# A change to a kernel

A Trainium2 kernel in Tile. Each change is traced through the code before it is run; then its result is given, and at the end why.

## The inputs

From the reference program:

~~~python
D_MODEL = 1024
BATCH = 1
SEQ = 512
DEPTH = 1
HEAD_SIZE = 64
D_RWKV = D_MODEL
N_HEADS_RWKV = D_RWKV // HEAD_SIZE
DECAY_RANK = 64
AAA_RANK = 64
GATE_RANK = 128
VRES_RANK = 32
D_CONV = D_MODEL
CONV_WIDTH = 31
D_FF = 4 * D_MODEL
RMS_EPS = 1e-6
LN_EPS = 1e-5
GN_EPS = 64e-5
N_SHIFT = 3 * D_RWKV + DECAY_RANK + AAA_RANK + GATE_RANK
N_COLS = N_SHIFT + 2 * D_CONV + D_RWKV + D_CONV
RWKV_SPLITS = [D_RWKV, 2 * D_RWKV, 3 * D_RWKV, 3 * D_RWKV + DECAY_RANK, 3 * D_RWKV + DECAY_RANK + AAA_RANK]
kernel_name = "rwkv7_conformer_gated_hybrid"
_first_inputs = setup_inputs
_narrow_inputs = setup_inputs
~~~

The reference program's inputs, by name, type and shape:

~~~text
x: float32 [1, 512, 1024]
c: float32 [1, 1024]
norm_mix_gain: float32 [1, 1024]
norm_ffn_gain: float32 [1, 1024]
ada_w: float32 [1, 1024, 6144]
ada_b: float32 [1, 6144]
w_in: float32 [1, 1024, 7424]
w_in_vres: float32 [0, 1024, 32]
mu_shift: float32 [1, 3328]
mu_vres: float32 [0, 32]
w0: float32 [1, 1024]
w_decay_up: float32 [1, 64, 1024]
a0: float32 [1, 1024]
w_aaa_up: float32 [1, 64, 1024]
w_gate_up: float32 [1, 128, 1024]
k_k: float32 [1, 1024]
k_a: float32 [1, 1024]
r_k: float32 [1, 16, 64]
gn_gain: float32 [1, 1024]
gn_bias: float32 [1, 1024]
v0: float32 [0, 1024]
w_vres_up: float32 [0, 32, 1024]
conv_w: float32 [1, 31, 1024]
conv_b: float32 [1, 1024]
conv_ln_gain: float32 [1, 1024]
conv_ln_bias: float32 [1, 1024]
w_out: float32 [1, 2048, 1024]
w_ff_in: float32 [1, 1024, 4096]
w_ff_out: float32 [1, 4096, 1024]
final_gain: float32 [1024]
~~~

## The kernel

This version passes the check below. Parts that the changes do not touch are left out, as marked.

~~~python
import math
from contextlib import ExitStack, nullcontext
import concourse.bass as bass
import concourse.tile as tile
from concourse import mybir
from concourse._compat import with_exitstack
F32 = mybir.dt.float32
F32R = mybir.dt.float32r
I32 = mybir.dt.int32
AF = mybir.ActivationFunctionType
ALU = mybir.AluOpType
AX = mybir.AxisListType
PSUM = bass.MemoryType.PSUM
DRAM = bass.MemoryType.DRAM
P = 128
T = 512
D = 1024
KT = D // P
NT = T // P
DFF = 4096
CW = 31
C = 64
NCHK = T // C
N_SHIFT = 3328
LORA = 3072
U1 = 3328
U2 = 4352
GA = 5376
GB = 6400
ECON = math.exp(-0.5)
ORDER = (
    "U1:0v R0 R1:0v I0 U4 R2:0v R3 V0 T1:500 U3 M0 O0 T4 S0:2000 U2:0v I1:100 V1 O1:200 M1 T3:2000 Y0 R4 "
    "R5 G0 T2 U6:100 I2 V2:200 G1 S1:500 T6 U7 Y1 R6 M2 O2 R7 T7 I3:1000 V3:1000 U5 S2:100 O3 Y2 U0:100 "
    "G2 T5:100 M3 T0 N:1000 B7:2000 B6 S3 B0:100 G5:100 B2 G3 B3 Y3 G6 L L G7:0v B4 L:2000 L:200 L:1000 "
    "W:2000 L:1000 L W:1000v B1:0v B5:0v A3:200 W A0 W:100 W:1000 W:0v G4:200v W:1000 W:2000 L:1000 "
    "L:2000 A5:2000 W:500v W:0v A1:1000 W:200 W:1000 W:200v W:100 L:100 W:0v W:500 "
    "W:1000v W:1000v W:500v A2 W A4 W:1000v W:200 W:0v W W:100v W:200 W:200v W:2000 W:0v W:100 W W:200 "
)
WLATE = 9
FLATE = 0
NFQ = 4
BKB = 4
EENG = "p1q22222"
WENG = "vv"
HF2 = (1, 1, 1, 2)
GFI = 0
SPR = 4
LHP = 100
NFF = 4
ACE = "sssssvss"
XTE = "ssss"
HFE = "svsssssv"
XD = 0
DENG = lambda nc: nc.vector
EORD = "a0:500 x0:100 d1 s0:200 w0:200 x1:200 x2 a1:500 d2 s1:50 d3 a2 s2:50 m0:50 w1 x3:50 a3:200 m1:100 s3:50 m2:50 m3"
@with_exitstack
def tile_rwkv7_conformer(
    ctx: ExitStack, tc: tile.TileContext,
    x, c, norm_mix_gain, norm_ffn_gain, ada_w, ada_b, w_in, mu_shift, w0, w_decay_up, a0, w_aaa_up,
    w_gate_up, k_k, k_a, r_k, gn_gain, gn_bias, conv_w, conv_b, conv_ln_gain, conv_ln_bias,
    w_out, w_ff_in, w_ff_out, final_gain, out,
):
    nc = tc.nc
    V, S, G, PE = nc.vector, nc.scalar, nc.gpsimd, nc.tensor
    def row(ap):
        return ap.rearrange("(o n) -> o n", o=1)
    x2d, out2d = x[0], out[0]
    w_in2, ada2 = w_in[0], ada_w[0]
    const = ctx.enter_context(tc.tile_pool(name="const", bufs=1))
    wp = ctx.enter_context(tc.tile_pool(name="wp", bufs=3))
    dram = ctx.enter_context(tc.tile_pool(name="dram", bufs=1, space=DRAM))
    ident = const.tile([P, P], F32, name="ident")
    ones = const.tile([P, P], F32, name="ones")
    blk1 = const.tile([P, P], F32, name="blk1")
    tri = const.tile([P, P], F32, name="tri")
    mask = const.tile([P, P], F32, name="mask")
    G.memset(ident, 0.0)
    G.affine_select(out=ident, in_=ident, compare_op=ALU.not_equal, fill=1.0, base=0,
                    pattern=[[-1, P]], channel_multiplier=1)
    G.memset(ones, 1.0)
    G.memset(blk1, 0.0)
    G.memset(blk1[0:64, 0:64], 1.0)
    G.memset(blk1[64:128, 64:128], 1.0)
    G.affine_select(out=tri, in_=blk1, compare_op=ALU.is_ge, fill=0.0, base=0,
                    pattern=[[1, P]], channel_multiplier=-1)
    for r0 in (0, 64):
        G.affine_select(out=mask[r0:r0 + 64, 0:64], in_=ones[r0:r0 + 64, 0:64], compare_op=ALU.is_gt,
                        fill=0.0, base=0, pattern=[[1, 64]], channel_multiplier=-1)
        G.affine_select(out=mask[r0:r0 + 64, 64:128], in_=ones[r0:r0 + 64, 0:64], compare_op=ALU.is_ge,
                        fill=0.0, base=0, pattern=[[1, 64]], channel_multiplier=-1)
    VEC = {}
    vt = const.tile([P, 106], F32, name="vt")
    ab = const.tile([P, 56], F32, name="ab")
    cw = const.tile([P, CW * KT], F32, name="cw")
    modv = const.tile([P, 4, KT], F32, name="modv")
    modt = [const.tile([P, KT], F32, name=f"modt{i}") for i in range(3)]
    om = const.tile([P, 26], F32, name="om")
    ka1 = const.tile([P, KT], F32, name="ka1")
    kah = const.tile([P, KT], F32, name="kah")
    a0h = const.tile([P, KT], F32, name="a0h")
    kkn = const.tile([P, KT], F32, name="kkn")
    kkh = const.tile([P, KT], F32, name="kkh")
    cact = const.tile([P, KT], F32, name="cact")
    xsum = const.tile([P, NT, 1], F32, name="xsum")
    hp = ctx.enter_context(tc.tile_pool(name="hp", bufs=1))
    hh = hp.tile([P, KT, T], F32R, name="hh")
    hl = hp.tile([P, KT, T], F32R, name="hl")
    def ahead(n):
        return tc.high_priority(offset=n) if n else nullcontext()
    rk_flat = r_k[0].rearrange("h n -> (h n)")
    def rsqrt_small(dst, v, tmp):
        V.tensor_scalar(dst.bitcast(I32), v.bitcast(I32), -0.5, 1597463007.0, op0=ALU.mult, op1=ALU.add)
        for _ in range(3):
            V.tensor_tensor(tmp, dst, dst, op=ALU.mult)
            V.scalar_tensor_tensor(tmp, tmp, -0.5, v, op0=ALU.mult, op1=ALU.mult)
            V.scalar_tensor_tensor(dst, tmp, 1.5, dst, op0=ALU.add, op1=ALU.mult)
    def rstd_rows(dst, ss, scale, epsv, tmp):
        V.tensor_scalar(ss, ss, scale, epsv, op0=ALU.mult, op1=ALU.add)
        rsqrt_small(dst, ss, tmp)
    HK = KT // 2
    def split(raw, shape, nm, eng=None, own=None):
        pool, tag, n = own or (wp, "w", 3)
        th, tl_ = (tag, tag) if tag == "mg" else (tag + "hi", tag + "lo")
        hi = pool.tile(shape, F32R, tag=th, name=f"hi_{nm}", bufs=n)
        lo = pool.tile(shape, F32R, tag=tl_, name=f"lo_{nm}", bufs=n)
        S.copy(hi, raw)
        (eng or V).tensor_tensor(lo, raw, hi.bitcast(F32), op=ALU.subtract)
        return hi, lo
    def wcol(src, c0, nm, eng=None, own=None):
        v = src.rearrange("(g k p) n -> g p k n", p=P, k=HK)
        out_ = []
        for g in range(2):
            raw = wp.tile([P, HK, P], F32, tag="wraw", name=f"raw_{nm}{g}")
            nc.sync.dma_start(out=raw, in_=v[g, :, :, c0:c0 + P])
            out_.append(split(raw, [P, HK, P], f"{nm}{g}", eng, own))
        return out_
    def mm3(ps, w, m):
        for k in range(KT):
            last = mm3k(ps, w, m, k)
        return last
    def mm3k(ps, w, m, k, ts_=slice(0, T), first=None):
        mh, ml = m
        wh, wl = w[k // HK]
        i = k % HK
        first = k == 0 if first is None else first
        PE.matmul(ps[:, ts_], wh[:, i, :], mh[:, k, ts_], start=first, stop=False, skip_group_check=True)
        PE.matmul(ps[:, ts_], wh[:, i, :], ml[:, k, ts_], start=False, stop=False, skip_group_check=True)
        return PE.matmul(ps[:, ts_], wl[:, i, :], mh[:, k, ts_], start=False, stop=(k == KT - 1),
                         skip_group_check=True)
    mgd = [dram.tile([P, T], F32, name=f"mgd{j}") for j in range(2 * KT)]
    bod = [dram.tile([P, T], F32, name=f"bod{j}") for j in range(KT)]
    yad = [dram.tile([P, T], F32, name=f"yad{j}") for j in range(KT)]
    czd = [dram.tile([P, T], F32, name=f"czd{j}") for j in range(KT)]
    cst = const.tile([P, NT, KT, 6], F32, name="cst")
    xq = ctx.enter_context(tc.tile_pool(name="xq", bufs=1))
    def tok_halves(nm):
        return [xq.tile([P, 2, D], F32, tag="RT", name=f"{nm}{i}", bufs=2) for i in range(2)]
    x1, gate, first_ff, tail = [], [], [], {}
    def xrow(tt):
        return x1[tt // 2][:, tt % 2, :]
    ada_rows = ada2.rearrange("(k p) n -> p k n", p=P)
    tpool = {}
    def mod_half(dst, seg, h, eng):
        n, tag = (3, "aacc") if x1 else (1, "w1")
        acc = tpool[0].tile([P, 512], F32, tag=tag, name=f"aacc{seg}{h}", bufs=1)
        for k in range(KT):
            a = tpool[0].tile([P, 512], F32, tag="ar", name=f"ar{seg}{h}{k}", bufs=n)
            nc.sync.dma_start(out=a, in_=ada_rows[:, k, seg * D + 512 * h:seg * D + 512 * h + 512])
            if k == 0:
                eng.tensor_scalar(acc, a, cact[:, 0:1], None, op0=ALU.mult)
            else:
                eng.scalar_tensor_tensor(acc, a, cact[:, k:k + 1], acc, op0=ALU.mult, op1=ALU.add)
        return acc
    def mod_cols(psp, tag, dst, acc, seg, h):
        pm = psp.tile([P, 4], F32, tag=tag, name=f"pmv{seg}{h}")
        for i in range(4):
            PE.matmul(pm[:, i:i + 1], acc[:, i * P:(i + 1) * P], ones[:, 0:1], start=True, stop=True)
        V.tensor_tensor(dst[:, 4 * h:4 * h + 4], pm, ab[:, 8 * seg + 4 * h:8 * seg + 4 * h + 4], op=ALU.add)
    def gate_half(psp, tag, dst, seg, h):
        acc = mod_half(None, seg, h, V)
        pb = psp.tile([P, 512], F32, tag=tag, name=f"pgt{seg}{h}")
        PE.matmul(pb, ones, acc, start=True, stop=True)
        hs = slice(512 * h, 512 * h + 512)
        V.tensor_tensor(dst[:, hs], pb, dst[:, hs], op=ALU.add)
    def wrow(src, r0, h, nm, eng=None, own=None):
        raw = wp.tile([P, 512], F32, tag="wraw", name=f"raw_{nm}")
        nc.sync.dma_start(out=raw, in_=src[r0:r0 + P, h * 512:(h + 1) * 512])
        return split(raw, [P, 512], nm, eng, own)
    pp = ctx.enter_context(tc.tile_pool(name="pp", bufs=1, space=PSUM, reuse_waits="tile"))
    cq = ctx.enter_context(ExitStack())
    pq = cq.enter_context(tc.tile_pool(name="pq", bufs=1, space=PSUM, reuse_waits="tile"))
    early = {}
    lo_eng = [G]
    with tc.tile_pool(name="e1", bufs=1) as e1, tc.tile_pool(name="e2", bufs=2) as e2:
        xt = e1.tile([P, NT, D], F32, name="xt")
        crow = e1.tile([KT, P], F32, name="crow")
        rows = [e1.tile([P, P], F32, name=f"rows{i}") for i in range(4)]
# ... lines 198 to 203 left out
        def load_ada(j):
            for s, o in ((1, D), (0, 0)):
                araw[j, s] = e2.tile([P, KT, 256], F32, tag="araw", name=f"araw{j}{s}", bufs=5)
                nc.sync.dma_start(out=araw[j, s], in_=adv[:, :, o + 256 * j:o + 256 * j + 256])
        load_ada(0)
        nc.sync.dma_start(out=rows[0][0:48, :], in_=ada_b[0].rearrange("(t p) -> t p", p=P))
        nc.sync.dma_start(out=rows[0][48:56, :], in_=norm_mix_gain[0].rearrange("(t p) -> t p", p=P))
        nc.sync.dma_start(out=rows[0][56:128, :], in_=cwr[0:72])
        pt = pq.tile([P, 512], F32, tag="m", name="ptc", bufs=2)
        PE.transpose(pt[:, 0:KT], crow, ident[0:KT, 0:KT])
        sgc = e1.tile([P, KT], F32, name="sgc")
# ... lines 215 to 217 left out
        crep = e1.tile([P, KT, 32], F32, name="crep")
        V.tensor_copy(crep, cact.rearrange("p (k o) -> p k o", o=1).to_broadcast([P, KT, 32]))
        pick = e1.tile([P, 1], F32, name="pick")
        V.tensor_reduce(pick, ident.rearrange("p (g r) -> p g r", r=32)[:, :, 0:1].rearrange("p g r -> p (g r)"),
                        op=ALU.add, axis=AX.X)
        ss = e1.tile([P, NT], F32, name="ss")
        rs = e1.tile([P, NT], F32, name="rs")
        sst = e1.tile([P, NT], F32, name="sst")
        sq = e1.tile([P, D], F32, name="sq")
# ... lines 227 to 229 left out
        drs = e1.tile([P, NT, P], F32, name="drs")
# ... lines 231 to 239 left out
        pt = pq.tile([P, 512], F32, tag="m", name="ptab", bufs=2)
# ... lines 241 to 244 left out
        EARLY = (("lora", LORA, "pp"), ("glo", LORA + P, "pp"), ("k0", D, "o"), ("v0", 2 * D, "y"))
        ew = {n: [None, None] for n, _, _ in EARLY}
        wv = w_in2.rearrange("(g k p) n -> g p k n", p=P, k=HK)
        def load_w(g):
            for n, c0, _ in EARLY:
                raw = e2.tile([P, HK, P], F32, tag="eraw", name=f"raw_{n}{g}", bufs=8)
                nc.sync.dma_start(out=raw, in_=wv[g, :, :, c0:c0 + P])
                ew[n][g] = split(raw, [P, HK, P], f"{n}{g}", G if WENG[g] == "g" else V, (e2, "e", 8))
        for n, _, tag in EARLY:
            early[n] = (pq if tag == "y" else pp).tile([P, T], F32, tag=tag, name=f"ps_{n}",
                                                       bufs=2 if tag == "pp" else 1)
        accs = {}
        def mod_acc(j):
            for s in (1, 0):
                a = araw[j, s]
                how = EENG[2 * j + s]
                if how == "q":
                    both = EENG[2 * j] == EENG[2 * j + 1]
                    n = 512 if both else 256
                    if s == 1 or not both:
                        pr_ = pq.tile([P, n], F32, tag="rs", name=f"prow{s}{j}")
                    o = 256 if both and s == 0 else 0
                    for k in range(KT):
                        g = 32 * (k % 4)
                        PE.matmul(pr_[g:g + 32, o:o + 256], crep[:, k, :], a[:, k, :], start=(k < 4), stop=(k >= 4),
                                  skip_group_check=True)
                    if s == 0 or not both:
                        acc = e2.tile([P, n], F32, tag=f"acq{n}", name=f"acq{s}{j}")
# ... lines 273 to 277 left out
                if how != "p":
                    acc = accs[j, s] = e2.tile([P, 256], F32, tag=f"acc{s}", name=f"acc{s}{j}")
# ... lines 280 to 312 left out
                else:
                    pr_ = pq.tile([1, 256], F32, tag="rs", name=f"prow{s}{j}")
                    for k in range(KT):
                        PE.matmul(pr_, cact[:, k:k + 1], a[:, k, :], start=(k == 0), stop=(k == KT - 1))
                    accs[j, s] = e2.tile([1, 256], F32, tag="arow", name=f"arow{s}{j}")
                    S.copy(accs[j, s], pr_)
        xT = {}
        def x_t(j):
            for k in (2 * j, 2 * j + 1):
                xT[k] = pq.tile([P, 512], F32, tag="m", name=f"ptx{k}", bufs=2)
                for tt in range(NT):
                    if XD:
                        PE.matmul(xT[k][:, tt * P:(tt + 1) * P], xt[:, tt, k * P:(k + 1) * P], drs[:, tt, :],
                                  start=True, stop=True)
                    else:
                        PE.transpose(xT[k][:, tt * P:(tt + 1) * P], xt[:, tt, k * P:(k + 1) * P], ident)
        def stage(j):
            pm = pq.tile([P, 4], F32, tag="q", name=f"pm{j}")
# ... lines 331 to 341 left out
            for k in (2 * j, 2 * j + 1):
                hf = e2.tile([P, T], F32, tag="hf", name=f"hf{k}")
                if HFE[k] == "v":
                    V.tensor_scalar(hf, xT[k], modv[:, 1, k:k + 1], modv[:, 0, k:k + 1], op0=ALU.mult, op1=ALU.add)
                else:
                    S.activation(hf, xT[k], AF.Identity, scale=modv[:, 1, k:k + 1], bias=modv[:, 0, k:k + 1])
                S.copy(hh[:, k, :], hf)
                V.tensor_tensor(hl[:, k, :], hf, hh[:, k, :].bitcast(F32), op=ALU.subtract)
        def early_mm(j):
            for n, _, _ in EARLY:
                for k in (2 * j, 2 * j + 1):
                    mm3k(early[n], ew[n], (hh, hl), k)
        for op in EORD.split():
            op, hp = (op + ":0").split(":")[:2]
            with ahead(int(hp)):
                {"x": x_t, "s": stage, "d": load_ada, "w": load_w, "m": early_mm, "a": mod_acc}[op[0]](int(op[1]))
        r = 0
# ... lines 359 to 367 left out
        for i, (dst, n0) in enumerate(((vt, 106), (cw[:, 72:200], 128), (cw[:, 200:248], 48))):
            pt = pq.tile([P, 512], F32, tag="m", name=f"ptv{i}", bufs=2)
# ... lines 370 to 378 left out
    with ExitStack() as c1:
        lp = c1.enter_context(tc.tile_pool(name="lp", bufs=1, reuse_waits="tile"))
        qp = cq.enter_context(tc.tile_pool(name="qp", bufs=1, reuse_waits="tile"))
        tp = tpool[0] = cq.enter_context(tc.tile_pool(name="tp", bufs=1, reuse_waits="tile"))
        def proj(c0, nm):
            w = wcol(w_in2, c0, nm, lo_eng[0])
            ps = pp.tile([P, T], F32, tag="pp", name=f"ps_{nm}", bufs=2)
            mm3(ps, w, (hh, hl))
            return ps
        def shift(dst, ps, m):
            S.activation(dst, ps, AF.Copy, scale=om[:, m:m + 1])
            V.scalar_tensor_tensor(dst[:, 1:T], ps[:, 0:T - 1], VEC["mu"][:, m:m + 1], dst[:, 1:T],
                                   op0=ALU.mult, op1=ALU.add)
        tl = qp.tile([65, T], F32, name="tl")
        lo2 = qp.tile([P, T], F32, name="lo2")
        sgl = lp.tile([P, T], F32, name="sgl")
# ... lines 395 to 400 left out
        def chunks(t_):
            return t_.rearrange("p (c s) -> p c s", s=C)
        def rkv_pair(j):
            jp = slice(j * P, j * P + P)
            WD = tp.tile([65, P], F32, tag="WD", name=f"WD{j}")
            WA = tp.tile([P, P], F32, tag="WA", name=f"WA{j}")
# ... lines 407 to 409 left out
            sg = tp.tile([P, NT, P], F32, tag="sg", name=f"sg{j}")
            pz = pq.tile([P, NT, P], F32, tag="m", name=f"pzz{j}", bufs=2)
# ... lines 412 to 416 left out
            for n, o in (("k", D), ("v", 2 * D), ("r", 0)):
                ps = early.pop(f"{n}{j}", None)
                ps = proj(o + j * P, f"{n}{j}") if ps is None else ps
                rkv[n] = tp.tile([P, T], F32, tag="t" + n, name=f"t{n}{j}", bufs=dict(k=2, v=4, r=1)[n])
                shift(rkv[n], ps, o // P + j)
            return prep_pair(j, rkv["r"], rkv["k"], rkv["v"], sg, WA)
        def prep_pair(j, rt, kt, vv, sg, WA):
            jc = slice(j, j + 1)
            pl = pq.tile([P, T], F32, tag="m", name=f"pl{j}", bufs=2)
            for tt in range(NT):
                PE.matmul(pl[:, tt * P:(tt + 1) * P], sg[:, tt, :], tri, start=True, stop=True)
            Pt = tp.tile([P, NCHK, 65], F32, tag="Pt", name=f"Pt{j}")
            Pi = tp.tile([P, NCHK, C], F32, tag="Pi", name=f"Pi{j}")
# ... lines 430 to 432 left out
            pa = pq.tile([P, T], F32, tag="m", name=f"pa{j}", bufs=2)
            PE.matmul(pa, WA[64:128, :], lo2[64:128, :], start=True, stop=True)
            at = tp.tile([P, T], F32, tag="sg", name=f"at{j}")
            S.activation(at, pa, AF.Tanh, bias=a0h[:, jc], scale=0.5)
            w1 = tp.tile([P, T], F32, tag="w1", name=f"w1_{j}")
            S.activation(w1, kt, AF.Square, scale=VEC["k_k"][:, jc])
            pn = pq.tile([P, T], F32, tag="m", name=f"pn{j}", bufs=2)
# ... lines 440 to 443 left out
            AR = qp.tile([P, NCHK, P], F32, tag="AR", name=f"AR{j}", bufs=4)
            BK = qp.tile([P, NCHK, P], F32, tag="BK", name=f"BK{j}", bufs=BKB)
# ... lines 446 to 453 left out
            pb = pq.tile([P, T], F32, tag="m", name=f"pb{j}", bufs=2)
            PE.matmul(pb, blk1, rt, start=True, stop=True)
            bo = tp.tile([P, T], F32, tag="w1", name=f"bo{j}")
            V.tensor_tensor(bo, pb, vv, op=ALU.mult)
            nc.sync.dma_start(out=bod[j], in_=bo)
            pc = qp.tile([P, NCHK, 1], F32, tag="pc", name=f"pc{j}", bufs=4)
            G.tensor_copy(pc, Pt[:, :, 64:65])
            return dict(AR=AR, BK=BK, v=vv, pc=pc, j=j)
        def products(q, prs):
            d1 = dram.tile([3, 32, 32, 32], F32, name=f"d1_{q}")
            pcq[q] = qp.tile([C, NCHK, 4, 1], F32, tag="pcq", name=f"pcq{q}", bufs=2)
            for pr, d in enumerate(prs):
                j, AR, BK = d["j"], d["AR"], d["BK"]
                M = qp.tile([P, NCHK, 2, P], F32, tag="M", name=f"M{j}", bufs=4)
                d["M"] = M
                for c4 in range(2):
                    for e in range(2):
                        pA = pq.tile([P, 4, P], F32, tag="m", name=f"pA{j}_{c4}{e}", bufs=2)
# ... lines 472 to 476 left out
                Mf = M.rearrange("p c h n -> p (c h) n")
                for b, (s0, t0) in enumerate(((0, 0), (32, 32), (0, 32))):
                    nc.sync.dma_start(out=d1[b, pr * 16:(pr + 1) * 16].rearrange("h s t -> s h t"),
                                      in_=Mf[s0:s0 + 32, :, t0:t0 + 32])
# ... lines 481 to 485 left out
        def solve(q, d1):
            d2 = dram.tile([2, 32, 32, 32], F32, name=f"d2_{q}")
            U = xq.tile([P, 32, 32], F32, tag="U", name=f"U{q}")
# ... lines 489 to 491 left out
            X = qp.tile([P, 16, 32], F32, tag="X", name=f"X{q}")
            tmp = qp.tile([P, 136], F32, tag="tmp", name=f"tmp{q}")
# ... lines 494 to 508 left out
        def scan_operands(q, prs):
            RV = []
            for c4 in range(2):
                rv = qp.tile([P, 4, 4, C], F32, tag="RV", name=f"RV{q}{c4}", bufs=2)
                RV.append(rv)
                for pr, d in enumerate(prs):
                    j, BK = d["j"], d["BK"]
                    for i in range(4 * c4, 4 * c4 + 4):
                        S.activation(BK[:, i, :], BK[:, i, :], AF.Copy, scale=d["pc"][:, i, :])
                    BT = qp.tile([P, 4, P], F32, tag="BT", name=f"BT{j}{c4}", bufs=4)
                    d["BT", c4] = BT
                    pB = pq.tile([P, 4, P], F32, tag="q", name=f"pB{j}_{c4}")
# ... lines 521 to 523 left out
                    pV = pq.tile([64, 4, P], F32, tag="q", name=f"pV{j}_{c4}")
# ... lines 525 to 529 left out
        def merge_inverses(q, d1, d2):
            RT = xq.tile([P, 32, C], F32, tag="RT", name=f"RT{q}", bufs=2)
            G.memset(RT[96:128, :, 0:32], 0.0)
            W = xq.tile([P, 4, 8, 32], F32, tag="U", name=f"W{q}")
            lay, grp = "h i t -> i h t", "(g x) i t -> g i x t"
            for g in range(4):
                gs = slice(32 * g, 32 * g + 32)
                for m, src in enumerate((d1[2], d2[0], d2[1])):
                    nc.sync.dma_start(out=W[gs, m], in_=src[8 * g:8 * g + 8].rearrange(lay))
            nc.sync.dma_start(out=RT[64:96, :, 0:32], in_=d2[0].rearrange(lay))
            nc.sync.dma_start(out=RT[96:128, :, 32:64], in_=d2[1].rearrange(lay))
            V.transpose(W[:, 3].rearrange("p x t -> p (x t)"), W[:, 1].rearrange("p x t -> p (x t)"))
            for a, b, dst in ((0, 3, 1), (1, 2, None)):
                px = pq.tile([P, 8, 32], F32, tag="q", name=f"px{q}{a}")
# ... lines 544 to 552 left out
        def scan(q, prs, RVs, RT):
            yq = qp.tile([P, NT, 4, C], F32, tag="yq", name=f"yq{q}")
            st = qp.tile([P, NT, 4, 6], F32, tag="st", name=f"st{q}")
            for cc in range(NCHK):
# ... lines 557 to 559 left out
                if cc % 2 == 0:
                    py = pq.tile([P, 4, C], F32, tag="y", name=f"py{q}{cc}")
                yv = py[yo:yo + 64]
                pr_ = pq.tile([P, 4, C], F32, tag="rs", name=f"pr{q}{cc}")[xo:xo + 64]
                for h in range(4):
                    PE.matmul(pr_[:, h, :], prs[h // 2]["M"][lo:P, cc, h % 2, 0:C], RV[lo:P, h, :],
                              start=True, stop=True)
                    if cc:
                        AR = prs[h // 2]["AR"][0:64, cc]
                        PE.matmul(yv[:, h, :], AR[:, 0:C] if h % 2 else AR[:, C:P], RV[0:64, h, :],
                                  start=(h == 0), stop=False, skip_group_check=True)
                Rs = qp.tile([P, 4, C], F32, tag="Rs", name=f"Rs{q}{cc}")
                S.copy(Rs[64:128], pr_)
                if 0 < cc < NCHK - 1:
                    Sd = qp.tile([64, 4, C], F32, tag="Sd", name=f"Sd{q}{cc}")
                    DENG(nc).tensor_tensor(Sd, RV[0:64], pcq[q][:, cc].to_broadcast([64, 4, C]), op=ALU.mult)
                ps_ = pq.tile([P, 4, C], F32, tag="rs", name=f"psa{q}{cc}")[xo:xo + 64]
# ... lines 577 to 580 left out
                if cc < NCHK - 1:
                    pn = pq.tile([P, 4, C], F32, tag="rs", name=f"pn{q}{cc}")[xo:xo + 64]
                for h in range(4):
# ... lines 584 to 586 left out
                    PE.matmul(yv[:, h, :], prs[h // 2]["M"][:, cc, h % 2, C:P], RV[:, h, :],
                              start=(not cc and h == 0), stop=(h == 3), skip_group_check=True)
                if cc < NCHK - 1:
                    nv = RVs[(cc + 1) // 4][0:64, (cc + 1) % 4]
# ... lines 591 to 599 left out
        def group_norm(q, prs, yq, st):
            mv = qp.tile([P, NT * 4, 2], F32, tag="mv", name=f"mv{q}")
            rsd = qp.tile([P, NT * 4, 1], F32, tag="rsd", name=f"rsd{q}")
# ... lines 603 to 605 left out
            rst = qp.tile([P, NT * 4, 1], F32, tag="rst", name=f"rst{q}")
# ... lines 607 to 612 left out
            for pr, d in enumerate(prs):
                j = d["j"]
                pt = pq.tile([P, NT, P], F32, tag="y", name=f"pyt{q}{pr}")
                for tt in range(NT):
                    PE.transpose(pt[:, tt, :], yq[:, tt, 2 * pr:2 * pr + 2, :].rearrange("p h n -> p (h n)"), ident)
                yg = tp.tile([P, T], F32, tag="gy", name=f"yg{j}")
# ... lines 619 to 622 left out
        def conv_tile(j):
            ps2 = proj(U2 + j * P, f"u2_{j}")
            tp = tpool[0]
            gl = tp.tile([P, CW - 1 + T], F32, tag="gl", name=f"gl{j}", bufs=2)
            G.memset(gl[:, 0:CW - 1], 0.0)
            S.activation(gl[:, CW - 1:], ps2, AF.Tanh, scale=0.5)
            ps1 = proj(U1 + j * P, f"u1_{j}")
            V.scalar_tensor_tensor(gl[:, CW - 1:], gl[:, CW - 1:], 1.0, ps1, op0=ALU.add, op1=ALU.mult)
            return gl
        def conv_taps(j, gl):
            cz = tpool[0].tile([P, T], F32, tag="cz", name=f"cz{j}")
            S.activation(cz, gl[:, 0:T], AF.Identity, scale=cw[:, j:j + 1], bias=VEC["conv_b"][:, j:j + 1])
            for w in range(1, CW):
                V.scalar_tensor_tensor(cz, gl[:, w:w + T], cw[:, w * KT + j:w * KT + j + 1], cz,
                                       op0=ALU.mult, op1=ALU.add)
            nc.sync.dma_start(out=czd[j], in_=cz)
            pz = pp.tile([P, NT, P], F32, tag="o", name=f"pz{j}")
            for tt in range(NT):
                PE.transpose(pz[:, tt, :], cz[:, tt * P:(tt + 1) * P], ident)
            for tt in range(NT):
                V.bn_stats(cst[:, tt, j, :], pz[:, tt, :])
        def merged(k, t_, sc):
            if "mh" not in tail:
                nc.sync.dma_start(out=mgd[k], in_=t_)
                spilled.append((k, sc))
            else:
                keep(k, t_, sc)
        def keep(k, t_, sc):
            mh, ml = tail["mh"], tail["ml"]
            for part in (mh, ml):
                part[k] = tail["m2"].tile([P, T], F32R, tag="mg", name=f"m{'hl'[part is ml]}{k}", bufs=4 * KT)
            S.activation(mh[k], t_, AF.Copy, scale=sc)
            V.scalar_tensor_tensor(ml[k], t_, sc, mh[k].bitcast(F32), op0=ALU.mult, op1=ALU.subtract)
            ready.append(k)
        def gate_a(j):
            tp = tpool[0]
            wg = tp.tile([P, P], F32, tag="wg", name=f"wg{j}")
            nc.sync.dma_start(out=wg, in_=w_gate_up[0][:, j * P:(j + 1) * P])
            ps = proj(GA + j * P, f"ga{j}")
            ga = tp.tile([P, T], F32, tag="ga", name=f"gat{j}")
            S.activation(ga, ps, AF.Tanh, scale=0.5)
            pg = pp.tile([P, T], F32, tag="o", name=f"pg{j}")
            PE.matmul(pg, wg, sgl, start=True, stop=True)
            V.scalar_tensor_tensor(ga, ga, 1.0, pg, op0=ALU.add, op1=ALU.mult)
            gy = tp.tile([P, T], F32, tag="gy", name=f"gy{j}")
# ... lines 668 to 670 left out
        def conv_norm():
            cmv = const.tile([P, NT, 2], F32, name="cmv")
            crs = const.tile([P, NT, 1], F32, name="crs")
            for tt in range(NT):
                V.bn_aggr(cmv[:, tt, :], cst[:, tt, :, :])
            crt = const.tile([P, NT, 1], F32, name="crt")
            V.tensor_scalar(cmv[:, :, 1:2], cmv[:, :, 1:2], 1e-5, None, op0=ALU.add)
            rsqrt_small(crs, cmv[:, :, 1:2], crt)
            outs = []
            cn = xq.tile([P, 2, T], F32, tag="U", name="cn")
            for i, src in enumerate((cmv[:, :, 0:1], crs)):
                pb = pp.tile([P, T], F32, tag="o", name=f"pcn{i}")
                for tt in range(NT):
                    dg = tpool[0].tile([P, P], F32, tag="cz", name=f"dg{i}{tt}")
                    V.tensor_scalar(dg, ident, src[:, tt, :], None, op0=ALU.mult)
                    PE.matmul(pb[:, tt * P:(tt + 1) * P], ones, dg, start=True, stop=True)
                S.copy(cn[:, i, :], pb)
                outs.append(cn[:, i, :])
            return outs
        def gate_b(j, mean_b, rstd_b):
            tp = tpool[0]
            z = tp.tile([P, T], F32, tag="cz", name=f"z{j}")
            nc.sync.dma_start(out=z, in_=czd[j])
            V.tensor_tensor(z, z, mean_b, op=ALU.subtract)
            V.tensor_tensor(z, z, rstd_b, op=ALU.mult)
            S.activation(z, z, AF.Silu, scale=VEC["ln_gain"][:, j:j + 1], bias=VEC["ln_bias"][:, j:j + 1])
            ps = proj(GB + j * P, f"gb{j}")
            gb = tp.tile([P, T], F32, tag="gl", name=f"gbt{j}", bufs=2)
            S.activation(gb, ps, AF.Tanh, scale=0.5)
            V.scalar_tensor_tensor(z, gb, 1.0, z, op0=ALU.add, op1=ALU.mult)
            merged(KT + j, z, 0.5)
        quarters, scans, pcq = {}, {}, {}
        spilled, ready = [], []
        def enter_tail():
            cq.close()
            m2 = c1.enter_context(tc.tile_pool(name="m2", bufs=1, reuse_waits="tile"))
            p2 = ctx.enter_context(tc.tile_pool(name="p2", bufs=1, space=PSUM, reuse_waits="tile"))
            tail["ct"] = c1.enter_context(ExitStack())
            tpool[0] = tail["ct"].enter_context(tc.tile_pool(name="t2", bufs=1, reuse_waits="tile"))
            tail["m2"], tail["p2"] = m2, p2
            tail["mh"], tail["ml"] = {}, {}
            x1.extend(tok_halves("x1_"))
            gate.append(m2.tile([P, D], F32, tag="gt", name="gate_t"))
            nc.sync.dma_start(out=gate[0], in_=row(ada_b[0][2 * D:3 * D]).partition_broadcast(P))
            for i in range(2):
                nc.sync.dma_start(out=x1[i], in_=x2d.rearrange("(h t p) n -> h p t n", p=P, t=2)[i])
        def reload():
            k, sc = spilled.pop(0)
            t_ = tpool[0].tile([P, T], F32, tag="gy", name=f"mr{k}")
            nc.sync.dma_start(out=t_, in_=mgd[k])
            keep(k, t_, sc)
        wacc, wn = {}, [0, 0]
        def wo_step(h):
            n = wn[h]
            wn[h] += 1
            k = ready[n]
            if n == 0:
                wacc[h] = [tail["p2"].tile([P, 512], F32, tag="acc", name=f"acc_wo{h}{tt}", bufs=4)
                           for tt in range(NT)]
            own = (tail["m2"], "late", 16 - WLATE) if h == 1 and n >= WLATE else None
            wh, wl = wrow(w_out[0], P * k, h, f"wo{h}{n}", lo_eng[0], own)
            if own is None:
                for tt in range(NT):
                    wo_mm(h, n, tt, k, wh, wl)
                    if n == 15:
                        wo_out(h, tt)
                return
            late.append((n, k, wh, wl))
            if n < 15:
                return
            V.scalar_tensor_tensor(modt[2], modt[2], 1.0, VEC["nfg"], op0=ALU.add, op1=ALU.mult)
            tail["ct"].close()
            hpool = c1.enter_context(tc.tile_pool(name="hpool", bufs=2, reuse_waits="tile"))
            def late_mm(tt):
                for n, k, wh, wl in late:
                    wo_mm(h, n, tt, k, wh, wl)
            def ff_part(c0, c1_):
                for i in range(NFF):
                    for k in range(KT):
                        mm3k(first_ff[i], fw[i], (hh, hl), k, slice(c0, c1_), first=(c0 == 0 and k == 0))
            hs = {}
            late_mm(0)
            wo_out(h, 0)
            for tt in range(1, NT):
                late_mm(tt)
                hs[tt - 1] = h2_norm(hpool, tt - 1)
                wo_out(h, tt)
                if tt < NT - 1:
                    h2_tile(hpool, tt - 1, hs[tt - 1])
            fw = [wcol(w_ff_in[0], i * P, f"fi0{i}", G if GFI > i else None, (tail["m2"], "mg", 4 * KT)) for i in range(NFF)]
            first_ff.extend(pp.tile([P, T], F32, tag="pp", name=f"ps_fi0{i}", bufs=2) if i < 2 else
                            tail["p2"].tile([P, T], F32, tag="acc", name=f"ps_fi0{i}", bufs=4) for i in range(NFF))
# ... lines 763 to 767 left out
        def h2_norm(pool, tt):
            if tt % 2:
                xn = pool.tile([P, D], F32, tag="xn", name=f"xn{tt}", bufs=1)
            else:
                xn = xq.tile([P, D], F32, tag="U", name=f"xn{tt}")
            s_ = pool.tile([P, 3], F32, tag="srow", name=f"srow{tt}")
            v = xsum[:, tt, :]
            S.activation(xn[:, 0:512], xrow(tt)[:, 512:D], AF.Square, accum_out=s_[:, 0:1])
            V.scalar_tensor_tensor(v, s_[:, 0:1], 1.0 / D, v, op0=ALU.mult, op1=ALU.add)
            rsqrt_small(s_[:, 2:3], v, s_[:, 1:2])
            V.tensor_scalar(xn, xrow(tt), s_[:, 2:3], None, op0=ALU.mult)
            return xn
        def h2_tile(pool, tt, xn):
            dst = slice(tt * P, (tt + 1) * P)
            for g in range(2):
                if g == 0:
                    pt = tail["p2"].tile([P, 4, P], F32, tag="m", name=f"ph{tt}{g}")
                else:
                    pt = pp.tile([P, 4, P], F32, tag="o", name=f"ph{tt}{g}")
                hf = pool.tile([P, 4, P], F32, tag="hf2", name=f"hf2{tt}{g}")
                for i in range(4):
                    PE.transpose(pt[:, i, :], xn[:, (4 * g + i) * P:(4 * g + i + 1) * P], ident)
                for i in range(4):
# ... lines 791 to 794 left out
                    else:
                        V.tensor_scalar(hf[:, i, :], pt[:, i, :], modt[2][:, k:k + 1], modt[1][:, k:k + 1],
                                        op0=ALU.mult, op1=ALU.add)
                S.copy(hh[:, 4 * g:4 * g + 4, dst], hf)
                V.tensor_tensor(hl[:, 4 * g:4 * g + 4, dst], hf, hh[:, 4 * g:4 * g + 4, dst].bitcast(F32),
                                op=ALU.subtract)
        late = []
        def wo_mm(h, n, tt, k, wh, wl):
            mh, ml = tail["mh"], tail["ml"]
            ts_ = slice(tt * P, (tt + 1) * P)
            PE.matmul(wacc[h][tt], mh[k][:, ts_], wh, start=(n == 0), stop=False)
            PE.matmul(wacc[h][tt], mh[k][:, ts_], wl, start=False, stop=False)
            PE.matmul(wacc[h][tt], ml[k][:, ts_], wh, start=False, stop=(n == 15))
        def wo_out(h, tt):
            hs = slice(512 * h, 512 * h + 512)
            t_ = tail["m2"].tile([P, 512], F32, tag="t1", name=f"t1_wo{h}{tt}", bufs=2)
            V.tensor_tensor(t_, wacc[h][tt], gate[0][:, hs], op=ALU.mult)
            V.tensor_tensor(xrow(tt)[:, hs], xrow(tt)[:, hs], t_, op=ALU.add)
            if h == 0:
                S.activation(t_, xrow(tt)[:, hs], AF.Square, accum_out=xsum[:, tt, :])
                V.tensor_scalar(xsum[:, tt, :], xsum[:, tt, :], 1.0 / D, 1e-6, op0=ALU.mult, op1=ALU.add)
        def step(op):
            k, i = op[0], int(op[1:] or 0)
            if k == "R":
                quarters.setdefault(i // 2, []).append(rkv_pair(i))
            elif k == "I":
                scans[i] = products(i, quarters[i])
            elif k == "V":
                scans[i] = solve(i, scans[i])
            elif k == "O":
                scans["o", i] = scan_operands(i, quarters[i])
            elif k == "M":
                scans[i] = merge_inverses(i, *scans[i])
            elif k == "S":
                RT, RVs = scans[i], scans["o", i]
                scans[i] = scan(i, quarters[i], RVs, RT)
            elif k == "Y":
                group_norm(i, quarters[i], *scans[i])
                if i == 3:
                    enter_tail()
            elif k == "U":
                scans["gl", i] = conv_tile(i)
            elif k == "T":
                conv_taps(i, scans.pop(("gl", i)))
            elif k == "G":
                gate_a(i)
            elif k == "N":
                scans["cn"] = conv_norm()
            elif k == "B":
                gate_b(i, *scans["cn"])
            elif k == "L":
                reload()
            elif k == "A":
                seg, h = 2 + i // 2, i % 2
                if seg == 2:
                    gate_half(tail["p2"], "m", gate[0], seg, h)
                    return
                acc = mod_half(modt[seg - 2], seg, h, V)
                mod_cols(pp, "o", modt[seg - 2], acc, seg, h)
            elif k == "W":
                wo_step(int(wn[0] == 16))
        for op in ORDER.split():
            op, hp = (op + ":0").split(":")[:2]
            lo_eng[0] = V if hp.endswith("v") else G
            with ahead(int(hp.rstrip("v"))):
                step(op)
    p2 = tail["p2"]
    with tc.tile_pool(name="s3", bufs=2, reuse_waits="tile") as s3:
        gate_f = s3.tile([P, D], F32, name="gate_f", bufs=1)
        fgain = s3.tile([P, D], F32, name="fgain", bufs=1)
        tpool[0] = s3
        nc.sync.dma_start(out=gate_f, in_=row(ada_b[0][5 * D:6 * D]).partition_broadcast(P))
        nc.sync.dma_start(out=fgain, in_=row(final_gain).partition_broadcast(P))
        ssum = s3.tile([P, NT, 6], F32, name="ssum", bufs=1)
        def ff_rows(acc, n, k, wh, wl, fh, fl, tt):
            ts_ = slice(tt * P, (tt + 1) * P)
            PE.matmul(acc[tt], fh[:, k, ts_], wh, start=(n == 0), stop=False)
            PE.matmul(acc[tt], fh[:, k, ts_], wl, start=False, stop=False)
            PE.matmul(acc[tt], fl[:, k, ts_], wh, start=False, stop=(n == KT - 1))
        def ff_add(acc, h, tt, nm):
            hs = slice(512 * h, 512 * h + 512)
            t_ = s3.tile([P, 512], F32, tag="t1", name=f"t1_{nm}{h}{tt}")
            V.tensor_tensor(t_, acc[tt], gate_f[:, hs], op=ALU.mult)
            V.tensor_tensor(xrow(tt)[:, hs], xrow(tt)[:, hs], t_, op=ALU.add)
        def square_sum(c0, c1_, tt, i):
            sq = s3.tile([P, 512], F32, tag="f", name=f"sq{c0}{tt}")
            S.activation(sq[:, 0:c1_ - c0], xrow(tt)[:, c0:c1_], AF.Square, accum_out=ssum[:, tt, i:i + 1])
        def finish_first(tt):
            square_sum(0, 512, tt, 0)
            V.tensor_scalar(ssum[:, tt, 3:4], ssum[:, tt, 0:1], 1.0 / D, 1e-6, op0=ALU.mult, op1=ALU.add)
            G.tensor_tensor(xrow(tt)[:, 0:512], xrow(tt)[:, 0:512], fgain[:, 0:512], op=ALU.mult)
        def finish(acc, tt):
            v, r_, t_ = ssum[:, tt, 3:4], ssum[:, tt, 4:5], ssum[:, tt, 5:6]
            for i, c0 in enumerate((512, 768)):
                cs = slice(c0, c0 + 256)
                u = s3.tile([P, 512], F32, tag="t1", name=f"t1_last{tt}{i}")[:, 0:256]
                V.tensor_tensor(u, acc[tt][:, c0 - 512:c0 - 256], gate_f[:, cs], op=ALU.mult)
                V.tensor_tensor(xrow(tt)[:, cs], xrow(tt)[:, cs], u, op=ALU.add)
                square_sum(c0, c0 + 256, tt, 1 + i)
            G.tensor_tensor(xrow(tt)[:, 512:D], xrow(tt)[:, 512:D], fgain[:, 512:D], op=ALU.mult)
            for i in (1, 2):
                V.scalar_tensor_tensor(v, ssum[:, tt, i:i + 1], 1.0 / D, v, op0=ALU.mult, op1=ALU.add)
            rsqrt_small(r_, v, t_)
            S.activation(xrow(tt)[:, 0:512], xrow(tt)[:, 0:512], AF.Copy, scale=r_)
            V.tensor_scalar(xrow(tt)[:, 512:D], xrow(tt)[:, 512:D], r_, None, op0=ALU.mult)
            for h in range(2):
                hs = slice(512 * h, 512 * h + 512)
                nc.sync.dma_start(out=out2d[tt * P:(tt + 1) * P, hs], in_=xrow(tt)[:, hs])
        for fq in range(NFQ):
            fh = s3.tile([P, KT, T], F32R, tag="fh", name=f"fh{fq}")
            fl = s3.tile([P, KT, T], F32R, tag="fl", name=f"fl{fq}")
            for i in range(KT):
                if fq == 0 and i < NFF:
                    ps = first_ff[i]
                else:
                    w = wcol(w_ff_in[0], fq * D + i * P, f"fi{fq}{i}", G if fq == 0 and GFI > i else None)
                    ps = pp.tile([P, T], F32, tag="pp", name=f"ps_fi{fq}{i}", bufs=2)
                    mm_last = mm3(ps, w, (hh, hl))
                f = s3.tile([P, T], F32, tag="f", name=f"f{fq}{i}")
                S.activation(f, ps, AF.Relu)
                V.tensor_tensor(f, f, f, op=ALU.mult)
                S.copy(fh[:, i, :], f)
                V.tensor_tensor(fl[:, i, :], f, fh[:, i, :].bitcast(F32), op=ALU.subtract)
                if fq == 0 and i == max(SPR, NFF):
                    with tc.issue_after(mm_last.ins):
                        for h in range(2):
                            gate_half(p2, "m", gate_f, 5, h)
            last = fq == NFQ - 1
            for h in range(2):
                acc = [p2.tile([P, 512], F32, tag="acc", name=f"acc_fo{fq}{h}{tt}", bufs=4) for tt in range(NT)]
                held = []
                for k in range(KT):
                    own = (s3, "late", KT - FLATE) if last and h == 1 and k >= FLATE else None
                    with ahead(LHP if own else 0):
                        wh, wl = wrow(w_ff_out[0], fq * D + P * k, h, f"fo{fq}{h}{k}", None, own)
                    if own:
                        held.append((k, wh, wl))
                        continue
                    for tt in range(NT):
                        ff_rows(acc, k, k, wh, wl, fh, fl, tt)
                for tt in range(NT):
                    for k, wh, wl in held:
                        ff_rows(acc, k, k, wh, wl, fh, fl, tt)
                    if last and h == 1:
                        finish(acc, tt)
                        continue
                    ff_add(acc, h, tt, f"fo{fq}")
                    if last:
                        finish_first(tt)
_INS = ['x', 'c', 'norm_mix_gain', 'norm_ffn_gain', 'ada_w', 'ada_b', 'w_in', 'mu_shift', 'w0', 'w_decay_up', 'a0', 'w_aaa_up', 'w_gate_up', 'k_k', 'k_a', 'r_k', 'gn_gain', 'gn_bias', 'conv_w', 'conv_b', 'conv_ln_gain', 'conv_ln_bias', 'w_out', 'w_ff_in', 'w_ff_out', 'final_gain']
_OUTS = [((1, 512, 1024), "float32")]
def kernel(**inputs):
    import numpy as _np
    import concourse.bacc as _bacc
    import concourse.tile as _tile
    from concourse import mybir as _mybir
    from concourse.bass_utils import run_bass_kernel_spmd as _run
    nc = _bacc.Bacc("TRN2", target_bir_lowering=False, num_devices=1)
    arrays, args = {}, []
    for name in _INS:
        a = _np.ascontiguousarray(inputs[name])
        arrays[f"in_{name}_dram"] = a
        args.append(nc.dram_tensor(f"in_{name}_dram", a.shape, _mybir.dt.from_np(a.dtype), kind="ExternalInput").ap())
    for i, (shape, dtype) in enumerate(_OUTS):
        dt = _mybir.dt.from_np(_np.dtype(dtype))
        args.append(nc.dram_tensor(f"out_{i}_dram", shape, dt, kind="ExternalOutput").ap())
    with _tile.TileContext(nc) as tc:
        tile_rwkv7_conformer(tc, *args)
    r = _run(nc, [arrays], core_ids=[0])
    return r.results[0]["out_0_dram"]
~~~

## The check

Each version is built for the chip and then run in the instruction-level simulator with its race detector on. The run must end, and the outputs must be finite and agree with the reference within bounds. A version can fail by a data race, a semaphore race, a deadlock, NaN or inf, wrong values, a read of memory that it has not written, or a refusal by the build. The simulator fills memory that was never written with NaN and refuses most reads of bytes that still belong to an earlier tile. Tile gives a tile its slot at its first write; tiles of one tag take their slots in the order in which the code first writes them, while other ready work may be reordered; a deadlock over slots is found when the kernel is built.

## Change 1, to the kernel above

~~~diff
--- before.py
+++ after.py
@@ -33,7 +33,7 @@
     "R5 G0 T2 U6:100 I2 V2:200 G1 S1:500 T6 U7 Y1 R6 M2 O2 R7 T7 I3:1000 V3:1000 U5 S2:100 O3 Y2 U0:100 "
     "G2 T5:100 M3 T0 N:1000 B7:2000 B6 S3 B0:100 G5:100 B2 G3 B3 Y3 G6 L L G7:0v B4 L:2000 L:200 L:1000 "
     "W:2000 L:1000 L W:1000v B1:0v B5:0v A3:200 W A0 W:100 W:1000 W:0v G4:200v W:1000 W:2000 L:1000 "
-    "L:2000 A5:2000 W:500v W:0v A1:1000 W:200 W:1000 W:200v W:100 L:100 W:0v W:500 "
+    "L:2000 A5:2000 W:500v W:0v A7:200 A1:1000 W:200 W:1000 W:200v W:100 A6 L:100 W:0v W:500 "
     "W:1000v W:1000v W:500v A2 W A4 W:1000v W:200 W:0v W W:100v W:200 W:200v W:2000 W:0v W:100 W W:200 "
 )
 WLATE = 9
@@ -105,6 +105,7 @@
     hp = ctx.enter_context(tc.tile_pool(name="hp", bufs=1))
     hh = hp.tile([P, KT, T], F32R, name="hh")
     hl = hp.tile([P, KT, T], F32R, name="hl")
+    gate_ff = hp.tile([P, D], F32, name="gate_f")
     def ahead(n):
         return tc.high_priority(offset=n) if n else nullcontext()
     rk_flat = r_k[0].rearrange("h n -> (h n)")
@@ -711,7 +712,9 @@
             tail["mh"], tail["ml"] = {}, {}
             x1.extend(tok_halves("x1_"))
             gate.append(m2.tile([P, D], F32, tag="gt", name="gate_t"))
-            nc.sync.dma_start(out=gate[0], in_=row(ada_b[0][2 * D:3 * D]).partition_broadcast(P))
+            gate.append(gate_ff)
+            for i, seg in enumerate((2, 5)):
+                nc.sync.dma_start(out=gate[i], in_=row(ada_b[0][seg * D:seg * D + D]).partition_broadcast(P))
             for i in range(2):
                 nc.sync.dma_start(out=x1[i], in_=x2d.rearrange("(h t p) n -> h p t n", p=P, t=2)[i])
         def reload():
@@ -846,8 +849,8 @@
                 reload()
             elif k == "A":
                 seg, h = 2 + i // 2, i % 2
-                if seg == 2:
-                    gate_half(tail["p2"], "m", gate[0], seg, h)
+                if seg in (2, 5):
+                    gate_half(tail["p2"], "m", gate[seg == 5], seg, h)
                     return
                 acc = mod_half(modt[seg - 2], seg, h, V)
                 mod_cols(pp, "o", modt[seg - 2], acc, seg, h)
@@ -860,10 +863,8 @@
                 step(op)
     p2 = tail["p2"]
     with tc.tile_pool(name="s3", bufs=2, reuse_waits="tile") as s3:
-        gate_f = s3.tile([P, D], F32, name="gate_f", bufs=1)
+        gate_f = gate[1]
         fgain = s3.tile([P, D], F32, name="fgain", bufs=1)
-        tpool[0] = s3
-        nc.sync.dma_start(out=gate_f, in_=row(ada_b[0][5 * D:6 * D]).partition_broadcast(P))
         nc.sync.dma_start(out=fgain, in_=row(final_gain).partition_broadcast(P))
         ssum = s3.tile([P, NT, 6], F32, name="ssum", bufs=1)
         def ff_rows(acc, n, k, wh, wl, fh, fl, tt):
@@ -909,16 +910,12 @@
                 else:
                     w = wcol(w_ff_in[0], fq * D + i * P, f"fi{fq}{i}", G if fq == 0 and GFI > i else None)
                     ps = pp.tile([P, T], F32, tag="pp", name=f"ps_fi{fq}{i}", bufs=2)
-                    mm_last = mm3(ps, w, (hh, hl))
+                    mm3(ps, w, (hh, hl))
                 f = s3.tile([P, T], F32, tag="f", name=f"f{fq}{i}")
                 S.activation(f, ps, AF.Relu)
                 V.tensor_tensor(f, f, f, op=ALU.mult)
                 S.copy(fh[:, i, :], f)
                 V.tensor_tensor(fl[:, i, :], f, fh[:, i, :].bitcast(F32), op=ALU.subtract)
-                if fq == 0 and i == max(SPR, NFF):
-                    with tc.issue_after(mm_last.ins):
-                        for h in range(2):
-                            gate_half(p2, "m", gate_f, 5, h)
             last = fq == NFQ - 1
             for h in range(2):
                 acc = [p2.tile([P, 512], F32, tag="acc", name=f"acc_fo{fq}{h}{tt}", bufs=4) for tt in range(NT)]
~~~

### Trace

1. The diff, hunk by hunk.
- `ORDER`: adds `A7:200` before `A1:1000` and `A6` before the last `L:100`. These touch pool t2 (tags "aacc", "ar"), PSUM pool `p2` tag "m", and `gate[1]`.
- `hp`: new tile `gate_ff`, `[P, D]` fp32, 4096 bytes per partition, in a pool opened on `ctx`.
- `enter_tail`: appends `gate_ff` as `gate[1]`; loads `ada_b` segments 2 and 5 into `gate[0]` and `gate[1]`.
- `step`, branch "A": `seg in (2, 5)` goes to `gate_half` with `gate[seg == 5]`.
- `s3`: `gate_f = gate[1]`; the `s3` tile, its DMA and `tpool[0] = s3` are removed.
- FF loop: `mm_last` and the `tc.issue_after` block with two `gate_half` calls are removed.

2. Do the indices land correctly? `seg, h = 2 + i // 2, i % 2` gives A7 → (5, 1) and A6 → (5, 0). `gate[True]` is `gate[1]`; A0 and A1 give seg 2 and `gate[False]`, which is `gate[0]`. `mod_half` reads `ada_rows[:, k, seg * D + 512 * h : ... + 512]`: columns 5632 to 6144 for A7, 5120 to 5632 for A6, the ranges of the removed `gate_half(p2, "m", gate_f, 5, h)`. The bias slice `seg * D:seg * D + D` is 2048:3072 and 5120:6144, equal to the old slices. Each half is added once.

3. Who writes `gate[1]` before its first read? The DMA in `enter_tail`, called at `Y3`, fills all 128 × 1024 elements. A7 and A6 come later in `ORDER`, and `V.tensor_tensor(dst[:, hs], pb, dst[:, hs], op=ALU.add)` reads and rewrites one half each. The FF readers `ff_add` and `finish` are traced after the `ORDER` loop. All accesses go through one tile, so Tile tracks the chain. `hp` was entered on `ctx`, so the tile outlives `c1`, unlike `gate[0]` in `m2`.

4. Is `tpool[0]` open at A7 and A6? `enter_tail` sets it to t2, and `tail["ct"].close()` runs at `h == 1, n == 15`, the 32nd W. Counting W: row three of `ORDER` holds ten (n = 0 to 9). Row four holds `W:500v W:0v` (10, 11), A7, A1, `W:200 W:1000 W:200v W:100` (12 to 15), A6, `L:100`, `W:0v W:500` (h = 1, n = 0, 1). The last row holds fourteen. The total is 10 + 8 + 14 = 32, so both new steps precede the close. `x1` is filled, so `mod_half` takes `n, tag = (3, "aacc")`, tags that A3, A0 and A5 already created in t2; t2 does not grow.

5. Does `ready` still hold enough entries? G0 to G3 and B7, B6, B0, B2, B3 spill nine tiles, and `ORDER` holds ten plus one L tokens only if miscounted: row two has `L L L:2000 L:200 L:1000` (5), row three `L:1000 L L:1000` (3), row four `L:2000 L:100` (2), ten in all. G5 also precedes `Y3`, making ten spills, which agrees. But the last reload, `L:100`, follows the sixteenth W only if step 4 counted right, and `ready[15]` needs all sixteen tiles. Recount of row three: `W:2000`, `W:1000v`, `W`, `W:100`, `W:1000`, `W:0v`, `W:1000`, `W:2000` is eight, not ten. Step 4 is corrected: row four gives n = 8, 9, then A7, A1, n = 10 to 13, A6, `L:100`, n = 14, 15. The last row then must hold sixteen plus none: four before `A2`... counted as `W W W` (3), `W` (4), then `W:1000v W:200 W:0v W W:100v W:200 W:200v W:2000 W:0v W:100 W W:200` (16). The total is 8 + 8 + 16 = 32. The new steps add nothing to `ready` or `spilled`, and both still precede the close.

6. Can the new steps deadlock over slots? "aacc" has one slot; the write order is A3, A0, A5, A7, A1, A6, A2, A4. Each `acc` is released by its own matmuls, `PE.matmul(pb, ones, acc, ...)` or those of `mod_cols`, which need only a PSUM slot. "ar" cycles three slots: k = 0, 1, 2 take fresh ones, k = 3 waits for the VectorE read of k = 0, and k = 7 for that of k = 4. `p2` tag "m" has one slot, used in the order `pgt20`, `pgt51`, `pgt21`, `pgt50`, then `ph{tt}0`. Each `pgt` is freed by the add directly after it, which depends on the matmul into that `pgt` and on the bias DMA. Every holder is released by instructions traced before the next taker. A1 now waits behind A7, and `wo_out(0, tt)` at n = 15 waits on A0 only for `gate[0][:, 0:512]`; no cycle forms.

7. PSUM. `pb` is `[P, 512]` fp32, one bank, written with `start=True, stop=True`. The Trainium skill, page "PSUM — Partial Sum Buffer", states that such a first matmul clears the written bits over its own bank only. The open groups `wacc[0]` sit in the four "acc" slots, separate live tiles in other banks, so their sums survive. The same page allows VectorE one PSUM tensor input; the add has `pb` alone. No PSUM tag is new, and the bank count stays at `pp` 3 plus `p2` 5.

8. What leaves with the removed blocks? The `issue_after` edge ordered only the removed `gate_half` instructions. `mm_last` has no other printed use. After the `ORDER` loop no printed function reads `tpool[0]`: `wcol` and `wrow` use `wp` or `own`. In `s3` the 4096-byte tile, 2048 bytes of "aacc" and 6144 of "ar" go, against 4096 added in `hp`, a net drop of 8192.

9. Does SBUF hold 4096 more bytes in the earlier phases? The Trainium skill, page "SBUF — State Buffer", gives about 208 KiB usable per partition. Base pools: `const` about 5.5 KiB, `wp` 18, `hp` 32 + 4, `xq` 16 + 4; about 79.5.
- Early phase: `e1` about 26; `e2` has araw 40, eraw 16, e-splits 32, hf 4, accumulators up to about 12; total about 210 if every accumulator tag counts, less otherwise. Which accumulator tags exist depends on `EENG`.
- Main phase: `qp` has AR, BK 16 each, M 32, RV 8, BT 8, tl and lo2 4, X, yq, Rs, Sd and small tiles about 9.5; about 93.5. `tp` about 32, `lp` at least 2. Total about 207, with any tiles in left-out lines of `rkv_pair`, `prep_pair` and `solve` uncounted.
- Tail: `m2` has gt 4, mg 64, late 7 × 2 × 2 = 28, t1 4; t2 has gy 2, cz 2, gl 4, wg 0.5, ga 2, aacc 2, ar 6; total about 200, which fits.

10. The main phase is within 5 KiB, so in bytes. `const`: four 512 tiles plus `mask` 2560, vt 448, ab 224, cw 992, modv 128, modt 96, om 128, six of 32 = 192, xsum 32, cst 768, conv_norm 96: 5664. `wp` 18432, `hp` 36864, `xq` 20480, `lp` 2048: running 83488. `qp`: 16384 × 2 + 32768 + 8192 × 2 + 4096 + X 2048 + tmp 544 + yq 4096 + Rs, Sd 2048 + st 384 + mv, rsd, rst 256 + pc 128 + pcq 256 = 95776. `tp`: WD, WA, wg 1536, sg 2048, tk, tv, tr 14336, Pt 2080, Pi 2048, w1, gy, cz, ga 8192, gl 4352 = 34592. The sum is 213856 against 212992. Without the new tile it is 209760, which fits with 3232 bytes spare; the new 4096 exceeds that by 864, before any left-out tiles.

11. Weighing. Indices, write-before-read, slots and PSUM all close. The printed tiles of the main phase pass the approximate limit once `hp` holds `gate_ff`. The margin is under 1 KiB and the limit is approximate, so this is likely, not certain; should the space suffice, the version passes. The forecast is a refusal by the build for SBUF space.

Verdict before the run: the build refuses it (chance of passing: 30 in 100).

### Result

The version was refused by the build.

~~~text
ValueError: Not enough space for pool "tp" with 33.78125 kb per partition, max_allocated=0 in MemoryType.SB. There was 32.78125 kb per partition left
  Pool allocated at kernel.py:383
  line 959, in kernel: tile_rwkv7_conformer(tc, *args)
~~~

## Trying a fix

Steps 10 and 11 found it. The 33.78125 kb of "tp" is step 10's 34592 bytes; 32.78125 kb were left, 1 kb too few, because `gate_ff` takes 4 kb in `hp`. The gate needs space only from `enter_tail` on, with a DRAM tile carrying it into `s3`.

~~~diff
--- before.py
+++ after.py
@@ -106,5 +106,4 @@
     hh = hp.tile([P, KT, T], F32R, name="hh")
     hl = hp.tile([P, KT, T], F32R, name="hl")
-    gate_ff = hp.tile([P, D], F32, name="gate_f")
     def ahead(n):
         return tc.high_priority(offset=n) if n else nullcontext()
@@ -153,4 +152,5 @@
     yad = [dram.tile([P, T], F32, name=f"yad{j}") for j in range(KT)]
     czd = [dram.tile([P, T], F32, name=f"czd{j}") for j in range(KT)]
+    gfd = dram.tile([P, D], F32, name="gfd")
     cst = const.tile([P, NT, KT, 6], F32, name="cst")
     xq = ctx.enter_context(tc.tile_pool(name="xq", bufs=1))
@@ -713,5 +713,5 @@
             x1.extend(tok_halves("x1_"))
             gate.append(m2.tile([P, D], F32, tag="gt", name="gate_t"))
-            gate.append(gate_ff)
+            gate.append(m2.tile([P, D], F32, tag="gf", name="gate_ff"))
             for i, seg in enumerate((2, 5)):
                 nc.sync.dma_start(out=gate[i], in_=row(ada_b[0][seg * D:seg * D + D]).partition_broadcast(P))
@@ -862,7 +862,9 @@
             with ahead(int(hp.rstrip("v"))):
                 step(op)
+        nc.sync.dma_start(out=gfd, in_=gate[1])
     p2 = tail["p2"]
     with tc.tile_pool(name="s3", bufs=2, reuse_waits="tile") as s3:
-        gate_f = gate[1]
+        gate_f = s3.tile([P, D], F32, name="gate_f", bufs=1)
+        nc.sync.dma_start(out=gate_f, in_=gfd)
         fgain = s3.tile([P, D], F32, name="fgain", bufs=1)
         nc.sync.dma_start(out=fgain, in_=row(final_gain).partition_broadcast(P))
~~~

The main phase gets its 4 kb back, so "tp" fits with about 3 kb spare. The tail holds the same 4 kb in `m2`; with "t2" it comes to about 200 kb of 208. `s3` regains its old 4 kb tile without "aacc" and "ar". The store and the reload go through the tracked tile `gfd`, as `mgd` does, and the store is traced before `c1` closes. The remaining risk is a left-out tile or a second fault in the moved steps. Chance of passing: 88 in 100.

The patched version passed the check.

The run confirms that the freed 4 kb let every pool fit and that the early gate stays correct through `gfd`, in the simulator and not on a chip. The patch cures the fault. It gives up the direct hand-over: `s3` has its own `gate_f` again, filled through DRAM, and `m2` grows by 4 kb. Sharing tag "ga" with "w1" could free 2048 bytes, untested and dependent on left-out lines.

## Why change 1 failed

A pool must fit in the SBUF bytes per partition that the open pools leave. `hp` is entered on `ctx`, so its bytes stay reserved while `lp`, `qp` and `tp` are open, although `gate_ff` is first written in `enter_tail`. `tp` and `qp` are unchanged from the passing kernel. By arithmetic (not run), 37664 bytes were left there for `tp`, and that spare of 3072 protected it.

On a chip. The build refuses this version, so no program exists and nothing reaches a chip.

The trace in hindsight. Step 10 decided it: its 34592 bytes for `tp` match the message exactly. Its "3232 bytes spare" and 864 are counted from the approximate limit of 212992: the message implies a spare of 3072 and a shortfall of 1024. Step 11's "The margin is under 1 KiB" is false: it is exactly 1 KiB. The 160 bytes lie in left-out tiles or in the approximate limit of 212992.

Step 4 is false in "holds ten (n = 0 to 9)" and in the last row's "fourteen": the counts are eight and sixteen, as step 5 corrected. Its values of n for the row with A7 and A6 are each two too high, and `W:0v W:500` are n = 14 and 15 of h = 0, not n = 0 and 1 of h = 1. A6 therefore precedes n = 14 of h = 0. Step 5's "four before `A2`" is also false: three W precede `A2`, as its own count then shows. The row numbers in steps 4 and 5 hold only when the lines of `ORDER` are counted from zero.

Step 6's "k = 0, 1, 2 take fresh ones" is false for A7 and A6: A3, A0 and A5 have already used the three "ar" slots, so these tiles wait for VectorE reads of earlier tiles. Those reads are traced before them, so the step's conclusion stands.

Step 9's early total "about 210" counted every accumulator tag; the message names `tp`, so that phase likely fit. Step 9's "`tp` about 32" is too low, so its main total "about 207" understated the phase, as step 10 showed. The patched version keeps A7 and A6 and passes, which supports steps 2 and 7, the conclusion of step 6, and the order of writes and reads in step 3, in the simulator. It does not test step 3's placement in `hp`. No second fault showed.

To carry over. When a change moves a tile into a pool that also stays open through other phases, add its bytes to the fullest phase that the pool spans, not only to the phase that uses the tile, and sum that phase in bytes when it is near the SBUF limit.
